# A change to a kernel

A Trainium2 kernel in raw Bass for eight cores. Each change is traced through the code before it is run; then its result is given, and at the end why.

## The inputs

From the reference program:

~~~python
D_MODEL = 2048
BATCH = 4
SEQ = 4096
DEPTH = 1
CONV_WIDTH = D_MODEL // 2
CONV_KERNEL = 31
ATTN_WIDTH = D_MODEL - CONV_WIDTH
N_HEADS = 16
HEAD_DIM = ATTN_WIDTH // N_HEADS
MIX_WIDTH = CONV_WIDTH + ATTN_WIDTH
DILATED_PATTERNS = ((128, 1), (512, 4), (2048, 16))
SPLITS = (CONV_WIDTH, CONV_WIDTH, CONV_WIDTH, ATTN_WIDTH, ATTN_WIDTH, ATTN_WIDTH, ATTN_WIDTH)
IN_WIDTH = sum(SPLITS)
SPLIT_POINTS = tuple(int(i) for i in np.cumsum(SPLITS)[:-1])
RMS_EPS = 1e-6
LN_EPS = 1e-5
MASK_VALUE = -1e30
def setup_inputs(seed: int = 0) -> dict:
    key = jax.random.key(seed)
    ks = jax.random.split(key, 13)
    f32 = jnp.float32
    nrm = lambda k, shape, scale: jax.random.normal(k, shape, f32) * scale
    return {
        "x": nrm(ks[0], (BATCH, SEQ, D_MODEL), 1.0),
        "norm_g": 1.0 + nrm(ks[1], (DEPTH, D_MODEL), 0.02),
        "w_in": nrm(ks[2], (DEPTH, D_MODEL, IN_WIDTH), D_MODEL ** -0.5),
        "conv_w": nrm(ks[3], (DEPTH, CONV_KERNEL, CONV_WIDTH), CONV_KERNEL ** -0.5),
        "conv_b": nrm(ks[4], (DEPTH, CONV_WIDTH), 0.01),
        "conv_norm_g": 1.0 + nrm(ks[5], (DEPTH, CONV_WIDTH), 0.02),
        "conv_norm_b": nrm(ks[6], (DEPTH, CONV_WIDTH), 0.01),
        "conv_pw_w": nrm(ks[7], (DEPTH, CONV_WIDTH, CONV_WIDTH), CONV_WIDTH ** -0.5),
        "conv_pw_b": nrm(ks[8], (DEPTH, CONV_WIDTH), 0.01),
        "q_norm_g": 1.0 + nrm(ks[9], (DEPTH, HEAD_DIM), 0.02),
        "k_norm_g": 1.0 + nrm(ks[10], (DEPTH, HEAD_DIM), 0.02),
        "w_out": nrm(ks[11], (DEPTH, MIX_WIDTH, D_MODEL), MIX_WIDTH ** -0.5),
    }
~~~

## The kernel

This version passes the check below. Parts that the changes do not touch are left out, as marked.

~~~python
import numpy as np
import ml_dtypes
from contextlib import ExitStack
import concourse.bass as bass
import concourse.mybir as mybir
from concourse.bass_utils import run_bass_kernel_spmd
F32 = mybir.dt.float32
BF16 = mybir.dt.bfloat16
ALU = mybir.AluOpType
AF = mybir.ActivationFunctionType
D = 2048
S = 4096
NB = 4
TPC = 2048
TB = 1024
IN_W = 7168
COL = dict(val=0, glu=1024, gate=2048, q=3072, k=4096, v=5120, bg=6144)
RMS_EPS = 1e-6
LN_EPS = 1e-5
SB_BASE = 16512
SB_END = 229344
NVT = 45
def by_place(ap):
    return ap.rearrange("p (r j) -> p r j", r=16)
def in_time(ap):
    return ap.rearrange("p (r j) -> p j r", r=16)
def by_time(ap):
    return ap.rearrange("p (j r) -> p r j", r=16)
def sl(start, count, step=1):
    return slice(start, start + (count - 1) * step + 1, step)
class Signal:
    def __init__(self, sem, step, known):
        self.sem, self.step, self.known = sem, step, known
        self.n, self.values = 0, {}
    def tick(self, *key):
        self.n += self.step
        self.values[key] = self.n
        return self.sem, self.step
    def at(self, *key):
        return self.sem, self.known.get(key, 1)
    def now(self):
        return self.sem, self.n
class Signals:
    def __init__(self, nc, es, known):
        self.nc, self.es, self.known, self.all = nc, es, known, {}
    def make(self, name, step=1):
        s = Signal(self.es.enter_context(self.nc.semaphore(name)), step, self.known.get(name, {}))
        self.all[name] = s
        return s
    def table(self):
        return {n: s.values for n, s in self.all.items()}
class Psum:
    def __init__(self, sg, known):
        self.full_sem = [sg.make(f"psum_full{u}").sem for u in range(12)]
        self.free_sem = [sg.make(f"psum_free{u}").sem for u in range(12)]
        self.before, self.place, self.known = [None] * 8, {}, known
        self.uses = [0] * 12
    def take(self, key, unit):
        banks = (unit,) if unit < 8 else (2 * unit - 16, 2 * unit - 15)
        held = {self.before[b] for b in banks if self.before[b]}
        self.uses[unit] += 1
        self.place[key] = (unit, self.uses[unit])
        for b in banks:
            self.before[b] = self.place[key]
        return [(self.free_sem[u], n) for u, n in sorted(held)]
    def unit(self, key):
        return (self.place.get(key) or self.known[key])[0]
    def filled(self, key):
        return self.full_sem[self.unit(key)], 1
    def freed(self, key):
        return self.free_sem[self.unit(key)], 1
    def full(self, key):
        unit, n = self.known.get(key, (8, 1))
        return self.full_sem[unit], n
    def done(self, key):
        unit, n = self.known.get(key, (8, 1))
        return self.free_sem[unit], n
class Mem:
    def __init__(self, nc):
        self.nc, self.n = nc, 0
    def at(self, name, shape, dt, off):
        self.n += 1
        size = int(np.prod(shape[1:])) * (2 if dt == BF16 else 4)
        end = off + (size + 31) // 32 * 32
        assert end <= SB_END, (name, end)
        return self.nc.alloc_sbuf_tensor_at(f"{name}_{self.n}", list(shape), dt, offset=off), end
def build_once(known, known_units):
    nc = bass.Bass("TRN2", target_bir_lowering=False)
    dt_in = lambda name, shape, dt=F32: nc.dram_tensor(name, list(shape), dt, kind="ExternalInput").ap()
    xe = dt_in("xe", [2 * TPC, D])
    gb = dt_in("gb", [128, D])
    w_in = dt_in("w_in", [D, IN_W])
    taps_d = dt_in("taps", [128, 8, 144])
    vecq_d = dt_in("vecq", [128, 3, 32])
    pwb_d = dt_in("pwb", [128, 8])
    qkg_d = dt_in("qkg", [128, 2])
    pw_d = dt_in("pw", [1024, 1024])
    w_out = dt_in("w_out", [D, D])
    flag_d = dt_in("flag", [128, 1])
    masks_d = dt_in("masks", [128, 4, 1024], BF16)
    ident_d = dt_in("ident", [128, 128], BF16)
    onesbd_d = dt_in("onesbd", [128, 128], BF16)
    onesq_d = dt_in("onesq", [128, 128], BF16)
    identq_d = dt_in("identq", [128, 32], BF16)
    out_d = nc.dram_tensor("out", [TPC, D], F32, kind="ExternalOutput").ap()
    kT_s = nc.dram_tensor("kT_s", [8, 128, 2 * TPC], BF16, kind="Internal").ap()
    v_s = nc.dram_tensor("v_s", [2 * TPC, 8, 132], BF16, kind="Internal").ap()
    h_s = nc.dram_tensor("h_s", [128, 16, TB], BF16, kind="Internal").ap()
    u_s = nc.dram_tensor("u_s", [2, 4, 32, 4, 264], BF16, kind="Internal").ap()
    sw_s = nc.dram_tensor("sw_s", [2, 4, 32, 4, 256], BF16, kind="Internal").ap()
    d_s = nc.dram_tensor("d_s", [4, 1, TB], F32, kind="Internal").ap()
    es = ExitStack()
    sg = Signals(nc, es, known)
    P = Psum(sg, known_units)
    mem = Mem(nc)
    pos = SB_BASE
    def keep(name, shape, dt):
        nonlocal pos
        t, pos = mem.at(name, shape, dt, pos)
        return t
    hTA = keep("hT", [128, 16, TB], BF16)
    wbuf, wpw = [], []
    for i in range(3):
        wpw.append(mem.at(f"wbufpw{i}", [128, 8, 1024], BF16, pos)[0])
        wbuf.append(keep(f"wbuf{i}", [128, 16, 512], BF16))
    hTB = mem.at("hTB", [128, 16, TB], BF16, pos)[0]
    mixT = keep("mixT", [128, 16, TB], BF16)
    ident = keep("ident", [128, 128], BF16)
    onesbd = keep("onesbd", [128, 128], BF16)
    onesq = keep("onesq", [128, 128], BF16)
    identq = keep("identq", [128, 32], BF16)
    taps = keep("taps", [128, 8, 144], BF16)
    vecq = keep("vecq", [128, 3, 32], F32)
    vec05 = keep("vec05", [128, 2, 32], F32)
    vec025 = keep("vec025", [128, 2, 32], F32)
    pwb05 = keep("pwb05", [128, 8], F32)
    qkg = keep("qkg", [128, 2], F32)
    flag = keep("flag", [128, 1], F32)
    u_tail = keep("u_tail", [128, 8, 4, 8], BF16)
    arena = pos
# ... lines 141 to 144 left out
    def region(specs, start):
        out, p = {}, start
        for name, count, shape, dt in specs:
            ts = []
            for i in range(count):
                t, p = mem.at(name + (str(i) if count > 1 else ""), shape, dt, p)
                ts.append(t)
            out[name] = ts if count > 1 else ts[0]
        return out, p
    NORM_SPEC = [("xt", 3, [128, D], F32), ("xn", 2, [128, D], BF16), ("gbt", 1, [128, D], F32), ("ss", 2, [128, 1], F32),
                 ("rs", 2, [128, 1], F32)]
    KV_SPEC = [("vnat", 1, [128, 8, 8, 2, 66], BF16), ("ksq", 2, [128, TB], BF16), ("kln", 2, [128, TB], F32),
# ... lines 157 to 160 left out
    cvy, py = region([("y", 1, [128, 32, 256], F32)], arena)
    y = cvy["y"]
    gth, pe_ = mem.at("gth", [128, TB], F32, py)
    cvb, pc = region([("ybf", 2, [128, 4, 256], BF16), ("ysq", 2, [128, 4, 256], BF16), ("th", 1, [128, TB], F32),
                      ("ubf", 2, [128, 4, 264], BF16), ("us", 2, [128, 4, 264], BF16), ("wt", 2, [128, 144, 32], BF16)], pe_)
    lnb, pl = region([("th2", 2, [128, 4, 256], F32), ("vp", 2, [128, 4, 256], F32), ("mean", 1, [128, 256], F32),
                      ("tmp", 1, [128, 256], F32), ("rstd", 1, [128, 256], F32), ("swb", 2, [128, 4, 256], BF16),
                      ("swT", 1, [128, 8, TB], BF16)], pe_)
    qb, pq = region([("qsq", 2, [128, TB], BF16), ("qln", 1, [128, TB], F32)], pl)
    assert max(pc, pq) <= SB_END - 8192
# ... lines 171 to 175 left out
    atb.update(atb2)
    assert pa <= SB_END - 8192
    PP = [nc.alloc_psum_tensor(f"PP{i}", [128, 1024], F32) for i in range(4)]
    PPb = [t.bitcast(BF16) for t in PP]
    def bank(b):
        return PP[b // 2][:, (b % 2) * 512:(b % 2) * 512 + 512]
    def bank_bf(b):
        return PPb[b // 2][:, (b % 2) * 1024:(b % 2) * 1024 + 1024].rearrange("p (c t) -> p c t", c=8)
    def pair(key):
        return PP[P.unit(key) - 8]
    consts_in = sg.make("consts_in", 16)
    vec05_made = sg.make("vec05_made")
    masks_in = sg.make("masks_in", 16)
    kv_w_in = [sg.make(f"kv_w_in{i}", 16) for i in range(4)]
    w_in_slot = [sg.make(f"w_in{i}", 16) for i in range(3)]
    x_in = [sg.make(f"x_in{i}", 16) for i in range(3)]
    gb_in = sg.make("gb_in", 16)
    s0_ss = sg.make("s0_ss")
    s0_ln = sg.make("s0_ln")
    s0_rs = sg.make("s0_rs")
    s0_xn = sg.make("s0_xn")
    ones_set = sg.make("ones_set")
    ksq_made = sg.make("ksq_made")
    kexp_made = sg.make("kexp_made")
    k_stored = [sg.make(f"k_stored{i}", 16) for i in range(2)]
    v_stored = sg.make("v_stored", 16)
    h_stored = sg.make("h_stored", 16)
    h_in = sg.make("h_in", 16)
    htail_made = sg.make("htail_made")
    u_made = sg.make("u_made")
    u_stored = sg.make("u_stored", 16)
    u_in = [sg.make(f"u_in{i}", 16) for i in range(2)]
    wt_made = sg.make("wt_made")
    taps_in = sg.make("taps_in", 16)
    taps_made = sg.make("taps_made")
    ybf_made = sg.make("ybf_made")
    ysq_made = sg.make("ysq_made")
    stat_added = sg.make("stat_added")
    var_made = sg.make("var_made")
    rstd_ln = sg.make("rstd_ln")
    rstd_made = sg.make("rstd_made")
    y_centred = sg.make("y_centred")
    y_scaled = sg.make("y_scaled")
    th2_made = sg.make("th2_made")
    vp_made = sg.make("vp_made")
    sw_stored = sg.make("sw_stored", 16)
    sw_in = sg.make("sw_in", 16)
    swish_made = sg.make("swish_made")
    gth_made = sg.make("gth_made")
    k_in = [sg.make(f"k_in{i}", 16) for i in range(2)]
    vt_in = [sg.make(f"vt_in{i}", 16) for i in range(2)]
    qsq_made = sg.make("qsq_made")
    qexp_made = sg.make("qexp_made")
    gate_tanh = sg.make("gate_tanh")
    mask_made = sg.make("mask_made")
    pv_made = sg.make("pv_made")
    den_in = sg.make("den_in", 16)
    rden_made = sg.make("rden_made")
    den_out = sg.make("den_out", 16)
    inv_in = sg.make("inv_in", 16)
    scale_made = sg.make("scale_made")
    mixb_made = sg.make("mixb_made")
    xr_in = [sg.make(f"xr_in{i}", 16) for i in range(3)]
    ot_made = sg.make("ot_made")
    ot_out = [sg.make(f"ot_out{i}", 16) for i in range(2)]
    loads = []
    for b in (2, 3):
        loads += [("conv", b, "val", 0), ("conv", b, "glu", 0), ("conv", b, "val", 1), ("conv", b, "glu", 1)]
        loads += [("conv", b, "gate", 0), ("conv", b, "gate", 1), ("attn", b, "q", 0), ("attn", b, "q", 1)]
        loads += [("conv", b, "pw", 0), ("attn", b, "bg", 0), ("attn", b, "bg", 1)]
        loads += [("out", b, "out", i) for i in range(4)]
    order = {k: n for n, k in enumerate(loads)}
    def weight(stage, blk, kind, i=0):
        n = order[stage, blk, kind, i]
        return (wpw if kind == "pw" else wbuf)[n % 3], w_in_slot[n % 3].at(n), n
    ORDER = (0, 1, 3, 2)
    HOF = {0: hTB, 1: hTA, 3: hTB, 2: hTA}
    def norm_sp(e):
        for n in range(32):
# ... lines 255 to 257 left out
            for h in range(2):
                rows = sl(blk * TB + 2 * tt + h, 64, 16)
                e.dma_start(out=nb["xt"][n % 3][64 * h:64 * h + 64, :], in_=xe[rows, :]
                            ).then_inc(*(x_in[n % 3].tick(n) if h else x_in[n % 3].tick(n, 0)))
            if n == 0:
                e.dma_start(out=nb["gbt"][:], in_=gb).then_inc(*gb_in.tick())
            if n >= 2:
                yield
    def norm_act(e):
        for it in range(34):
# ... lines 268 to 277 left out
            if it < 32:
# ... lines 279 to 282 left out
                e.activation(out=nb["xn"][i][:], in_=nb["xt"][it % 3][:], func=AF.Square,
                             accum_out=nb["ss"][i][:]).then_inc(*s0_ss.tick(it))
                e.wait_ge(*s0_ss.now())
                e.activation(out=nb["rs"][i][:], in_=nb["ss"][i][:], func=AF.Ln, bias=RMS_EPS,
                             scale=1.0 / D).then_inc(*s0_ln.tick(it))
                e.wait_ge(*s0_ln.now())
                e.activation(out=nb["rs"][i][:], in_=nb["rs"][i][:], func=AF.Exp, scale=-0.5).then_inc(*s0_rs.tick(it))
            yield
    def norm_dve(e):
        e.wait_ge(*gb_in.at())
        for it in range(34):
# ... lines 294 to 310 left out
        for it in range(34):
# ... lines 312 to 324 left out
    def norm_steps(bg, i, slot):
        if i == 0:
            count = 1 if slot < 15 else 0
        else:
            count = slot % 2 if i < 3 else 0
        for _ in range(count):
            next(bg, None)
    def kv_pe(e, i, bg):
        blk = ORDER[i]
        H = HOF[blk]
# ... lines 335 to 337 left out
        for tt in range(8):
            e.wait_ge(*P.done(("tr", 8 * i + tt, 0)))
            e.wait_ge(*P.done(("tr", 8 * i + tt, 1)))
            for cb in range(2):
                if i == 0 and tt == 0:
                    e.wait_ge(*kv_w_in[cb].at())
                key, b = ("v", blk, cb, tt), (2 * tt + cb) % 6
# ... lines 345 to 351 left out
        def proj(hp, half):
            key = ("k", blk, hp)
            if half == 0:
                if i == 0 and hp % 4 == 0:
                    e.wait_ge(*kv_w_in[2 + hp // 4].at())
                for s in P.take(key, 8 + hp % 2):
                    e.wait_ge(*s)
            for c in range(16):
                m = e.matmul(pair(key)[:, half * 512:half * 512 + 512], lhsT=wkv[2 + hp // 4][:, c, (hp % 4) * 128:(hp % 4) * 128 + 128],
                             rhs=H[:, c, half * 512:half * 512 + 512], start=(c == 0), stop=(c == 15))
            if half == 1:
                m.then_inc(*P.filled(key))
# ... lines 364 to 379 left out
    def kv_act(e, i, bg):
        blk = ORDER[i]
# ... lines 382 to 395 left out
        for hp in range(8):
# ... lines 397 to 403 left out
            if hp >= 2:
                e.wait_ge(*P.done(("k", blk, hp - 2)))
            elif i:
                e.wait_ge(*P.done(("k", ORDER[i - 1], hp + 6)))
            e.activation(out=kvb["kln"][j][:].rearrange("p (j r) -> p j r", r=16), in_=in_time(pair(kn)[:]), func=AF.Ln,
# ... lines 409 to 411 left out
    def kv_dve(e, i, bg):
        blk = ORDER[i]
        vnat = kvb["vnat"]
        ones_v = vnat[:].rearrange("p t g h e -> p (t g h) e")[:, :, 64:66]
        if i == 0:
            e.memset(ones_v, 1.0).then_inc(*ones_set.tick(0, 0))
            e.wait_ge(*ones_set.now())
            e.tensor_scalar(out=ones_v, in0=ones_v, scalar1=flag[:, 0:1], scalar2=None, op0=ALU.mult).then_inc(*ones_set.tick(0))
            for _ in range(3):
                next(bg)
        for tt in range(8):
            norm_steps(bg, i, tt)
            if tt == 0 and i:
                e.wait_ge(*v_stored.at(ORDER[i - 1]))
            if tt == 0 and i == 2:
                e.memset(ones_v, 1.0).then_inc(*ones_set.tick(2))
            key = ("v", blk, 1, tt)
# ... lines 429 to 431 left out
        for hp in range(8):
# ... lines 433 to 435 left out
            if hp >= 2:
                e.wait_ge(*k_stored[j].at(blk, hp - 2))
            elif i:
                e.wait_ge(*k_stored[j].at(ORDER[i - 1], hp + 6))
            e.scalar_tensor_tensor(out=kvb["kTo"][j][:].rearrange("p (j r) -> p j r", r=16), in0=in_time(pair(key)[:]),
# ... lines 441 to 447 left out
    def kv_sp(e, i, bg):
        blk = ORDER[i]
# ... lines 450 to 452 left out
        for tt in range(8):
            norm_steps(bg, i, tt)
            if i == 2:
                for half in range(2):
                    e.wait_ge(*P.done(("tr", 23, half)))
                e.dma_start(out=h_s[:, 2 * tt:2 * tt + 2], in_=hTB[:, 2 * tt:2 * tt + 2]
                            ).then_inc(*(h_stored.tick() if tt == 7 else h_stored.tick(tt)))
        for cb in range(2):
            e.wait_ge(*P.done(("v", blk, cb, 7)))
            e.wait_ge(*P.done(("v", blk, cb, 6)))
            e.wait_ge(*P.done(("v", blk, cb, 5)))
        for h in range(2):
            e.dma_start(out=v_s[blk * TB:(blk + 1) * TB].rearrange("(j t h) g e -> h j t (g e)", h=2, t=8)[h],
                        in_=kvb["vnat"][64 * h:64 * h + 64].rearrange("p t g h e -> p t (g h e)")
                        ).then_inc(*(v_stored.tick(blk) if h else v_stored.tick(blk, 0)))
        for hp in range(8):
            norm_steps(bg, i, 8 + hp)
            e.wait_ge(*P.done(("k", blk, hp)))
            e.dma_start(out=kT_s[hp, :, blk * TB:(blk + 1) * TB],
                        in_=kvb["kTo"][hp % 2][:]).then_inc(*k_stored[hp % 2].tick(blk, hp))
    def of_phase(ap, q):
        return ap.rearrange("p (s q j) -> p q j s", q=4, j=64)[:, q]
    def by_steps(ap):
        return ap.rearrange("p (j s) -> p s j", s=4)
    def conv_pe(e, blk):
        def proj(kind, c, u):
            wb, w_ok, n = weight("conv", blk, kind, c // 4)
            e.wait_ge(*w_ok)
            key = (kind, blk, c)
            for s in P.take(key, u):
                e.wait_ge(*s)
            for half in range(2):
                for ck in range(16):
                    m = e.matmul(pair(key)[:, half * 512:half * 512 + 512], lhsT=wb[:, ck, (c % 4) * 128:(c % 4) * 128 + 128],
                                 rhs=hTA[:, ck, half * 512:half * 512 + 512], start=(ck == 0), stop=(ck == 15))
            m.then_inc(*P.filled(key))
            w_last[n] = key
        def halo(wi):
            for kind, name, b in (("hv", "val", 4), ("hg", "glu", 5)):
                wb, w_ok, n = weight("conv", blk, name, wi)
                e.wait_ge(*w_ok)
                key = (kind, wi)
                for s in P.take(key, b):
                    e.wait_ge(*s)
                for j in range(4):
                    for ck in range(16):
                        m = e.matmul(bank(b)[:, 32 * j:32 * j + 32], lhsT=wb[:, ck, j * 128:(j + 1) * 128],
                                     rhs=htail[:, ck, :], start=(ck == 0), stop=(ck == 15))
                m.then_inc(*P.filled(key))
        def conv(c):
            key = ("cv", blk, c)
            for s in P.take(key, 10):
                e.wait_ge(*s)
            e.wait_ge(*u_in[c % 2].at(blk, c))
            e.wait_ge(*wt_made.at(blk, c))
            wt = cvb["wt"][c % 2][:].rearrange("k (x p) c -> k x (p c)", p=4)
            for g in range(4):
                for d in range(9):
                    m = e.matmul(pair(key)[:, 256 * g:256 * g + 256], lhsT=wt[:, 9 * g + d, :],
                                 rhs=cvb["us"][c % 2][:, g, 8 - d:264 - d], start=(d == 0), stop=(d == 8))
            m.then_inc(*P.filled(key))
        def stats(c):
            for kind, tile, ok, b in (("S", "ybf", ybf_made, 6), ("Q", "ysq", ysq_made, 7)):
                if c == 0:
                    for s in P.take((kind, blk), b):
                        e.wait_ge(*s)
                e.wait_ge(*ok.at(blk, c))
                for g in range(4):
                    m = e.matmul(bank(b)[:, 0:256], lhsT=onesq[:], rhs=cvb[tile][c % 2][:, g, :],
                                 start=(c == 0 and g == 0), stop=(c == 7 and g == 3))
                if c == 7:
                    m.then_inc(*P.filled((kind, blk)))
            if c < 7:
                m.then_inc(*stat_added.tick(blk, c))
        if blk == 2:
            e.wait_ge(*htail_made.at())
            halo(0)
        else:
            e.wait_ge(*h_in.at())
        for c in range(8):
            if blk == 2 and c == 4:
                halo(1)
            proj("val", c, 8)
            if c >= 5:
                proj("gate", c - 5, 10)
            proj("glu", c, 9)
            if c:
                conv(c - 1)
            if c >= 2:
                stats(c - 2)
        proj("gate", 3, 8)
        stats(6)
        proj("gate", 4, 9)
        conv(7)
        proj("gate", 5, 8)
        stats(7)
        proj("gate", 6, 9)
        proj("gate", 7, 10)
    def pw_pe(e, blk):
        wb, w_ok, n = weight("conv", blk, "pw")
        e.wait_ge(*w_ok)
        e.wait_ge(*sw_in.at(blk, 7))
        for co in range(8):
            key = ("pw", blk, co)
            for s in P.take(key, 10 + co % 2):
                e.wait_ge(*s)
            for half in range(2):
                for ci in range(8):
                    m = e.matmul(pair(key)[:, half * 512:half * 512 + 512], lhsT=wb[:, ci, co * 128:(co + 1) * 128],
                                 rhs=lnb["swT"][:, ci, half * 512:half * 512 + 512], start=(ci == 0), stop=(ci == 7))
            m.then_inc(*P.filled(key))
            w_last[n] = key
    def conv_act(e, blk):
        if blk == 2:
            e.wait_ge(*v_stored.at(2))
            e.wait_ge(*k_stored[0].at(2, 6))
            e.wait_ge(*k_stored[1].at(2, 7))
        else:
            e.wait_ge(*mixb_made.at(2, 7, 1))
        def squares(c):
            e.wait_ge(*P.done(("cv", blk, c)))
            if c >= 2:
                e.wait_ge(*stat_added.at(blk, c - 2))
            e.copy(out=cvb["ybf"][c % 2][:], in_=y[:, 4 * c:4 * c + 4, :]).then_inc(*ybf_made.tick(blk, c))
            e.activation(out=cvb["ysq"][c % 2][:], in_=y[:, 4 * c:4 * c + 4, :], func=AF.Square).then_inc(*ysq_made.tick(blk, c))
        def gate(c):
            e.wait_ge(*P.full(("gate", blk, c)))
            if c:
                e.wait_ge(*P.done(("gate", blk, c - 1)))
            e.activation(out=gth[:], in_=pair(("gate", blk, c))[:], func=AF.Tanh, scale=0.5).then_inc(*gth_made.tick(blk, c))
        for c in range(8):
            if c >= 5:
                gate(c - 5)
            if c:
                e.wait_ge(*u_made.at(blk, c - 1))
            if blk == 2 and c % 4 == 0:
                wi = c // 4
                e.wait_ge(*P.full(("hg", wi)))
                e.activation(out=cvb["th"][:, 0:128], in_=bank(5)[:, 0:128], func=AF.Tanh, scale=0.5).then_inc(*P.freed(("hg", wi)))
                e.wait_ge(*P.done(("hv", wi)))
            e.wait_ge(*P.full(("glu", blk, c)))
            e.activation(out=cvb["th"][:], in_=pair(("glu", blk, c))[:], func=AF.Tanh,
                         scale=0.5).then_inc(*P.freed(("glu", blk, c)))
            if c:
# ... lines 597 to 601 left out
        e.wait_ge(*P.done(("Q", blk)))
        e.activation(out=lnb["rstd"][:], in_=lnb["tmp"][:], func=AF.Ln, bias=LN_EPS).then_inc(*rstd_ln.tick(blk))
        e.wait_ge(*rstd_ln.now())
        e.activation(out=lnb["rstd"][:], in_=lnb["rstd"][:], func=AF.Exp, scale=-0.5).then_inc(*rstd_made.tick(blk))
        for c in range(8):
            i = c % 2
# ... lines 608 to 610 left out
            for g in range(4):
                n = 4 * c + g
                m = e.activation(out=lnb["th2"][i][:, g, :], in_=y[:, n, :], func=AF.Tanh, scale=vec05[:, 0, n:n + 1],
                                 bias=vec05[:, 1, n:n + 1])
            m.then_inc(*th2_made.tick(blk, c))
            for g in range(4):
                n = 4 * c + g
                m = e.activation(out=lnb["vp"][i][:, g, :], in_=y[:, n, :], func=AF.Identity, scale=vec025[:, 0, n:n + 1],
                                 bias=vec025[:, 1, n:n + 1])
            m.then_inc(*vp_made.tick(blk, c))
# ... lines 621 to 624 left out
    def conv_dve(e, blk):
# ... lines 626 to 629 left out
        def tap_weights(c):
            if c >= 2:
                e.wait_ge(*P.full(("cv", blk, c - 2)))
            e.tensor_tensor(out=cvb["wt"][c % 2][:], in0=identq[:].unsqueeze(1).to_broadcast([128, 144, 32]),
                            in1=taps[:, c, :].unsqueeze(2).to_broadcast([128, 144, 32]), op=ALU.mult).then_inc(*wt_made.tick(blk, c))
        def taken(c):
            e.wait_ge(*P.full(("cv", blk, c)))
            e.tensor_tensor(out=y[:, 4 * c:4 * c + 4, :], in0=pair(("cv", blk, c))[:].rearrange("p (g j) -> p g j", g=4),
                            in1=vecq[:, 0, 4 * c:4 * c + 4].unsqueeze(2).to_broadcast([128, 4, 256]),
                            op=ALU.add).then_inc(*P.freed(("cv", blk, c)))
        if blk == 2:
            e.wait_ge(*taps_made.at())
        tap_weights(0)
        tap_weights(1)
        def gated(c):
            e.wait_ge(*gth_made.at(blk, c))
            e.scalar_tensor_tensor(out=mixT[:, c, :], in0=gth[:], scalar=1.0, in1=pair(("gate", blk, c))[:],
                                   op0=ALU.add, op1=ALU.mult).then_inc(*P.freed(("gate", blk, c)))
        for c in range(8):
            ub = cvb["ubf"][c % 2]
            if blk == 2 and c == 5:
                e.wait_ge(*h_stored.at())
            if c >= 5:
                gated(c - 5)
            if blk == 2 and c % 4 == 0:
                wi = c // 4
                e.wait_ge(*P.done(("hg", wi)))
                e.wait_ge(*P.full(("hv", wi)))
                e.scalar_tensor_tensor(out=u_tail[:, c:c + 4].rearrange("p c q i -> p (c q i)"), in0=cvb["th"][:, 0:128],
                                       scalar=1.0, in1=bank(4)[:, 0:128], op0=ALU.add, op1=ALU.mult).then_inc(*P.freed(("hv", wi)))
            if c >= 2:
                e.wait_ge(*u_stored.at(blk, c - 2))
            elif blk == 3:
                e.wait_ge(*u_stored.at(2, c + 6))
            if blk == 2:
                e.wait_ge(*P.done(("hv", c // 4)))
            else:
                e.wait_ge(*u_made.at(2, c))
            e.tensor_copy(out=ub[:, :, 0:8], in_=u_tail[:, c])
            e.wait_ge(*P.done(("glu", blk, c)))
            for q in range(4):
                m = e.scalar_tensor_tensor(out=ub[:, q, 8:264].rearrange("p (j s) -> p j s", s=4), in0=of_phase(cvb["th"][:], q),
                                           scalar=1.0, in1=of_phase(pair(("val", blk, c))[:], q), op0=ALU.add, op1=ALU.mult)
                if q == 2:
                    m.then_inc(*u_made.tick(blk, c, 0))
            m.then_inc(*P.freed(("val", blk, c)))
            e.wait_ge(*P.done(("val", blk, c)))
            e.tensor_copy(out=u_tail[:, c], in_=ub[:, :, 256:264]).then_inc(*u_made.tick(blk, c))
            if c == 1 and blk == 3:
                e.wait_ge(*ot_out[0].at(2, 30))
                e.wait_ge(*ot_out[1].at(2, 31))
            if c:
                taken(c - 1)
            if 1 <= c < 7:
                tap_weights(c + 1)
        gated(3)
        gated(4)
        taken(7)
        gated(5)
        mean, rstd, tmp = lnb["mean"], lnb["rstd"], lnb["tmp"]
        e.wait_ge(*P.full(("S", blk)))
        e.wait_ge(*P.full(("Q", blk)))
        e.tensor_scalar(out=mean[:], in0=bank(6)[:, 0:256], scalar1=1.0 / 1024, scalar2=None,
                        op0=ALU.mult).then_inc(*P.freed(("S", blk)))
        e.wait_ge(*P.done(("S", blk)))
        e.tensor_tensor(out=tmp[:], in0=mean[:], in1=mean[:], op=ALU.mult).then_inc(*var_made.tick(blk))
        e.wait_ge(*var_made.now())
        e.scalar_tensor_tensor(out=tmp[:], in0=bank(7)[:, 0:256], scalar=1.0 / 1024, in1=tmp[:], op0=ALU.mult,
                               op1=ALU.subtract).then_inc(*P.freed(("Q", blk)))
        def each(ap):
            return ap[:].unsqueeze(1).to_broadcast([128, 4, 256])
        def scaled(c):
            yc = y[:, 4 * c:4 * c + 4, :]
            e.tensor_tensor(out=yc, in0=yc, in1=each(mean), op=ALU.subtract).then_inc(*y_centred.tick(blk, c))
            e.wait_ge(*y_centred.now())
            if c == 0:
                e.wait_ge(*rstd_made.at(blk))
            e.tensor_tensor(out=yc, in0=yc, in1=each(rstd), op=ALU.mult).then_inc(*y_scaled.tick(blk, c))
        scaled(0)
        for c in range(8):
            i = c % 2
            if c < 7:
                scaled(c + 1)
            e.wait_ge(*vp_made.at(blk, c))
            e.wait_ge(*th2_made.at(blk, c))
            if c >= 2:
                e.wait_ge(*sw_stored.at(blk, c - 2))
            e.scalar_tensor_tensor(out=lnb["swb"][i][:], in0=lnb["th2"][i][:], scalar=1.0, in1=lnb["vp"][i][:], op0=ALU.add,
                                   op1=ALU.mult).then_inc(*swish_made.tick(blk, c))
            if c in (1, 3):
                gated(6 + c // 2)
            if c >= 5:
                q_dve(e, blk, c - 5)
    def pw_dve(e, blk):
        for c in range(8):
            e.wait_ge(*P.done(("gate", blk, c)))
        for co in range(8):
            key = ("pw", blk, co)
            e.wait_ge(*P.full(key))
            for q in range(4):
                out = mixT[:, co, :].rearrange("p (s q j) -> p q s j", q=4, j=64)[:, q]
                m = e.scalar_tensor_tensor(out=out, in0=by_steps(pair(key)[:, 256 * q:256 * q + 256]), scalar=pwb05[:, co:co + 1],
                                           in1=out, op0=ALU.add, op1=ALU.mult)
            m.then_inc(*P.freed(key))
    def conv_sp(e, blk):
        for c in range(8):
            us = cvb["us"][c % 2]
            e.wait_ge(*u_made.at(blk, c))
            if c >= 2:
                e.wait_ge(*u_in[c % 2].at(blk, c - 2))
            elif blk == 3:
                e.wait_ge(*u_in[c % 2].at(2, c + 6))
            e.dma_start(out=u_s[c % 2].rearrange("g c q j -> (g c) q j"), in_=cvb["ubf"][c % 2][:]).then_inc(*u_stored.tick(blk, c))
            e.wait_ge(*u_stored.now())
            if c >= 2:
                e.wait_ge(*P.full(("cv", blk, c - 2)))
            for q in range(4):
                e.dma_start(out=us[32 * q:32 * q + 32], in_=u_s[c % 2, :, :, q, :].rearrange("g c j -> c g j")
                            ).then_inc(*(u_in[c % 2].tick(blk, c) if q == 3 else u_in[c % 2].tick(blk, c, q)))
        for c in range(8):
            e.wait_ge(*swish_made.at(blk, c))
            if c >= 2:
                e.wait_ge(*sw_in.at(blk, c - 2))
            elif blk == 3:
                e.wait_ge(*sw_in.at(2, c + 6))
            e.dma_start(out=sw_s[c % 2].rearrange("q c g j -> (q c) g j"), in_=lnb["swb"][c % 2][:]).then_inc(*sw_stored.tick(blk, c))
            e.wait_ge(*sw_stored.now())
            for g in range(4):
                e.dma_start(out=lnb["swT"][32 * g:32 * g + 32, c, :].rearrange("p (q j) -> p q j", q=4),
                            in_=sw_s[c % 2, :, :, g, :].rearrange("q c j -> c q j")
                            ).then_inc(*(sw_in.tick(blk, c) if g == 3 else sw_in.tick(blk, c, g)))
    def q_pe(e, blk):
        def proj(hp, half):
            wb, w_ok, n = weight("attn", blk, "q", hp // 4)
            key = ("q", blk, hp)
            if half == 0:
                e.wait_ge(*w_ok)
                for s in P.take(key, 8 + hp % 2):
                    e.wait_ge(*s)
            for c in range(16):
                m = e.matmul(pair(key)[:, half * 512:half * 512 + 512], lhsT=wb[:, c, (hp % 4) * 128:(hp % 4) * 128 + 128],
                             rhs=hTA[:, c, half * 512:half * 512 + 512], start=(c == 0), stop=(c == 15))
            if half == 1:
                m.then_inc(*P.filled(key))
                w_last[n] = key
        proj(0, 0)
        proj(0, 1)
        for hp in range(8):
            if hp < 7:
                proj(hp + 1, 0)
            key = ("qn", blk, hp)
            for s in P.take(key, 10):
                e.wait_ge(*s)
            e.wait_ge(*qsq_made.at(blk, hp))
            for half in range(2):
                m = e.matmul(pair(key)[:, half * 512:half * 512 + 512], lhsT=onesbd[:],
                             rhs=qb["qsq"][hp % 2][:, half * 512:half * 512 + 512], start=True, stop=True)
            m.then_inc(*P.filled(key))
            if hp < 7:
                proj(hp + 1, 1)
    def q_act(e, blk, hp):
        key, qn, i = ("q", blk, hp), ("qn", blk, hp), hp % 2
        e.wait_ge(*P.full(key))
        if hp >= 2:
            e.wait_ge(*P.full(("qn", blk, hp - 2)))
        e.activation(out=qb["qsq"][i][:], in_=pair(key)[:], func=AF.Square).then_inc(*qsq_made.tick(blk, hp))
        e.wait_ge(*P.full(qn))
        if hp:
            e.wait_ge(*P.done(("q", blk, hp - 1)))
        e.activation(out=qb["qln"][:], in_=pair(qn)[:], func=AF.Ln, bias=RMS_EPS, scale=1.0 / 64).then_inc(*P.freed(qn))
        e.wait_ge(*P.done(qn))
        e.activation(out=qb["qln"][:], in_=qb["qln"][:], func=AF.Exp, scale=-0.5).then_inc(*qexp_made.tick(blk, hp))
    def q_dve(e, blk, hp):
        key = ("q", blk, hp)
        e.wait_ge(*qexp_made.at(blk, hp))
        e.scalar_tensor_tensor(out=mixT[:, 8 + hp, :], in0=pair(key)[:], scalar=qkg[:, 0:1], in1=qb["qln"][:],
                               op0=ALU.mult, op1=ALU.mult).then_inc(*P.freed(key))
    NSTEP = 48
    LAG = 2
    def step_of(k):
        return k // 6, k % 6 // 3, (2, 1, 0)[k % 3]
    def queries(ap, c):
        return ap.rearrange("p (s c v j) -> p c s v j", s=4, c=2, v=2)[:, c]
    def sums(ap):
        return ap.rearrange("p (s v j) -> p s v j", s=4, v=2)
    def units(c, pat):
        every = slice(0, 4)
# ... lines 817 to 828 left out
    def attn_pe(e, blk):
        def scores(k):
# ... lines 831 to 836 left out
            if k == 0:
                e.wait_ge(*P.done(("q", blk, 6)))
                e.wait_ge(*P.done(("q", blk, 7)))
            last = [None, None]
            for at in units(c, pat):
                col, n, k0, step, _, ss, vs, js = at
                for h in range(2):
                    hb = 64 * h
                    last[h] = e.matmul(pair(("s", blk, k, h))[:, col:col + n],
                                       lhsT=atb["kTw"][hp % 2][hb:hb + 64, sl(k0, 128, step)],
                                       rhs=queries(mixT[hb:hb + 64, 8 + hp, :], c)[:, ss, vs, js], start=True, stop=True)
            for h in range(2):
                last[h].then_inc(*P.filled(("s", blk, k, h)))
        def values(k):
            hp, c, pat = step_of(k)
            if k % 6 == 0:
                e.wait_ge(*vt_in[hp % 2].at(blk, hp))
            for h in range(2):
# ... lines 855 to 860 left out
                for u, at in enumerate(todo):
                    col, n, _, _, tile, ss, vs, js = at
                    m = e.matmul(sums(bank(4 + h))[:, ss, vs, js],
                                 lhsT=atb["vt"][hp % 2][:, tile, 2 * h:2 * h + 128],
                                 rhs=atb["pt"][(2 * k + h) % 6][:, col:col + n],
                                 start=(pat == 2 and u == 0), stop=(pat == 0 and u == len(todo) - 1), skip_group_check=True)
                m.then_inc(*(P.filled(key) if pat == 0 else pv_made.tick(blk, k, h)))
        def gate(k):
            hp, part = k // 6, k % 6
# ... lines 870 to 889 left out
    def acc_of(hp, h):
        return atb["acc"][hp % 2 * 2 + h]
    def half_of(ap, c):
        return ap.rearrange("p (s c x) -> p c s x", s=4, c=2)[:, c]
    def attn_act(e, blk):
        e.wait_ge(*P.done(("pw", blk, 6)))
        e.wait_ge(*P.done(("pw", blk, 7)))
        for k in range(NSTEP + LAG):
            for h in range(2):
                if k < NSTEP:
                    key = ("s", blk, k, h)
                    e.wait_ge(*P.full(key))
                    if k >= 3:
                        hp, c, pat = step_of(k - 3)
                        e.wait_ge(*(P.full(("o", blk, hp, h, c)) if pat == 0 else pv_made.at(blk, k - 3, h)))
                    e.activation(out=atb["pt"][(2 * k + h) % 6][:], in_=pair(key)[:], func=AF.Exp,
                                 scale=0.125).then_inc(*P.freed(key))
                if h == 0 and k >= LAG and (k - LAG) % 3 == 2:
                    hp, c, _ = step_of(k - LAG)
                    key = ("o", blk, hp, 0, c)
# ... lines 910 to 912 left out
                    e.copy(out=half_of(acc_of(hp, 0)[:], c), in_=bank(4).rearrange("p (s x) -> p s x", s=4)).then_inc(*P.freed(key))
            if k % 3 == 0 and k:
                hp, half = (k - 3) // 6, (k - 3) % 6 // 3
                key = ("bg", blk, hp, half)
# ... lines 917 to 921 left out
    def attn_dve(e, blk):
        if blk == 2:
            e.wait_ge(*masks_in.at())
        for k in range(NSTEP + LAG + 8):
            for h in range(2):
                if k < NSTEP:
# ... lines 928 to 930 left out
                    e.tensor_tensor(out=p[:], in0=p[:], in1=masks[:, (2 + c, 1, 0)[pat], :],
                                    op=ALU.mult).then_inc(*mask_made.tick(blk, k, h))
                if h == 0 and LAG <= k < NSTEP + LAG and (k - LAG) % 3 == 2:
                    hp, c, _ = step_of(k - LAG)
                    key = ("o", blk, hp, 1, c)
# ... lines 936 to 944 left out
            if k >= 15 and k % 6 == 3:
# ... lines 946 to 948 left out
                e.scalar_tensor_tensor(out=inv[:], in0=atb["sgb"][hp % 2][:], scalar=0.5, in1=inv[:], op0=ALU.mult,
                                       op1=ALU.mult).then_inc(*scale_made.tick(blk, hp))
                e.wait_ge(*scale_made.now())
                for h in range(2):
                    rows = slice(64 * h, 64 * h + 64)
# ... lines 954 to 961 left out
    def attn_sp(e, blk):
        e0 = blk * TB
        lo = e0 - 2 * TB
        def load_k(hp):
            e.dma_start(out=atb["kTw"][hp % 2][:], in_=kT_s[hp, :, lo:e0 + TB]).then_inc(*k_in[hp % 2].tick(blk, hp))
# ... lines 967 to 991 left out
        for hp in range(8):
            i = hp % 2
            for h in range(2):
                e.wait_ge(*P.done(("o", blk, hp, h, 1)))
                row = 64 - h
                e.dma_start(out=atb["den"][i][:, h, :], in_=acc_of(hp, h)[row:row + 1, :].rearrange("o (p x) -> o p x", x=8)
                            ).then_inc(*(den_in.tick(blk, hp) if h else den_in.tick(blk, hp, 0)))
            if hp + 2 < 8:
                load_k(hp + 2)
# ... lines 1001 to 1005 left out
            if hp:
                e.wait_ge(*mixb_made.at(blk, hp - 1, 1))
            e.wait_ge(*den_out.now())
            for h in range(2):
                e.dma_start(out=atb["inv"][64 * h:64 * h + 64, :], in_=d_s[2 * i + h].partition_broadcast(64)
                            ).then_inc(*(inv_in.tick(blk, hp) if h else inv_in.tick(blk, hp, 0)))
            if hp + 2 < 8:
                load_v(hp + 2, 1)
# ... lines 1014 to 1037 left out
    def out_dve(e, blk):
        for n in range(32):
            key = ("out", blk, n)
            e.wait_ge(*xr_in[n % 3].at(blk, n))
            if n >= 2:
                e.wait_ge(*ot_out[n % 2].at(blk, n - 2))
            e.wait_ge(*P.full(key))
            e.tensor_tensor(out=otb["ot"][n % 2][:], in0=bank(n % 6), in1=otb["xr"][n % 3][:],
                            op=ALU.add).then_inc(*P.freed(key))
    def out_sp(e, blk):
        def load(n):
            if n >= 3:
                e.wait_ge(*P.done(("out", blk, n - 3)))
            for h in range(2):
                rows = sl(blk * TB + 2 * (n % 8) + h, 64, 16)
                key = (blk, n) if h else (blk, n, 0)
                e.dma_start(out=otb["xr"][n % 3][64 * h:64 * h + 64, :],
                            in_=xe[rows, n // 8 * 512:n // 8 * 512 + 512]).then_inc(*xr_in[n % 3].tick(*key))
# ... lines 1056 to 1059 left out
        if blk == 2:
            e.wait_ge(*P.full(("bg", 2, 7, 1)))
            for half in range(2):
                e.dma_start(out=hTA[:, 8 * half:8 * half + 8], in_=h_s[:, 8 * half:8 * half + 8]
                            ).then_inc(*(h_in.tick() if half else h_in.tick(0)))
        for n in range(32):
            if n + 1 < 32:
# ... lines 1067 to 1074 left out
    with es, nc.Block() as block:
        @block.tensor
        def _(e):
            e.wait_ge(*vec05_made.at())
            norm = norm_pe(e)
            for i in range(4):
                kv_pe(e, i, norm)
            for blk in (2, 3):
                conv_pe(e, blk)
                q_pe(e, blk)
                pw_pe(e, blk)
                attn_pe(e, blk)
                out_pe(e, blk)
        @block.scalar
        def _(e):
            for n, (dst, src) in enumerate(((ident, ident_d), (onesbd, onesbd_d), (onesq, onesq_d), (identq, identq_d),
                                            (vecq, vecq_d), (pwb05, pwb_d), (qkg, qkg_d), (flag, flag_d))):
                e.dma_start(out=dst[:], in_=src).then_inc(*(consts_in.tick() if n == 7 else consts_in.tick(n)))
            norm = norm_act(e)
            for i in range(4):
# ... lines 1095 to 1102 left out
        def _(e):
# ... lines 1104 to 1106 left out
            e.tensor_scalar(out=vec05[:], in0=vecq[:, 1:3, :], scalar1=0.5, scalar2=None, op0=ALU.mult).then_inc(*vec05_made.tick())
            e.wait_ge(*vec05_made.now())
            norm = norm_dve(e)
            for i in range(4):
# ... lines 1111 to 1145 left out
        def _(e):
            norm = norm_sp(e)
            next(norm)
            for i in range(4):
                kv_sp(e, i, norm)
            for blk in (2, 3):
                conv_sp(e, blk)
                attn_sp(e, blk)
                out_sp(e, blk)
            e.wait_ge(*ot_out[0].now())
            e.wait_ge(*ot_out[1].now())
    return nc, sg.table(), P.place
def build_program():
    _, known, units = build_once({}, {})
    return build_once(known, units)[0]
def _masks():
# ... lines 1162 to 1176 left out
    for c in range(2):
        places = np.array([4 * (u // 2) + 2 * c + u % 2 for u in range(8)])
        r8, j8 = np.repeat(places, 8)[None, :], np.tile(np.arange(8), 8)[None, :]
        r16, j16 = np.repeat(places, 16)[None, :], np.tile(np.arange(16), 8)[None, :]
# ... lines 1181 to 1185 left out
def _taps(w):
    a = np.zeros((4, 32, 8, 4, 9, 4), np.float32)
    wg = w.reshape(31, 8, 4, 32)
    for q in range(4):
        for d in range(9):
            for p in range(4):
                k = 30 - (4 * d + p - q)
                if 0 <= k <= 30:
                    a[q, :, :, :, d, p] = wg[k].transpose(2, 0, 1)
    return np.ascontiguousarray(a.reshape(128, 8, 144))
def _consts():
    bf = ml_dtypes.bfloat16
    onesbd = np.zeros((128, 128), np.float32)
    onesbd[:64, :64] = 1
    onesbd[64:, 64:] = 1
    return dict(masks=_masks().astype(bf), ident=np.eye(128, dtype=np.float32).astype(bf),
                onesbd=onesbd.astype(bf), onesq=np.kron(np.eye(4, dtype=np.float32), np.ones((32, 32), np.float32)).astype(bf),
                identq=np.tile(np.eye(32, dtype=np.float32), (4, 1)).astype(bf))
def kernel(x, norm_g, w_in, conv_w, conv_b, conv_norm_g, conv_norm_b, conv_pw_w, conv_pw_b,
# ... lines 1205 to 1207 left out
    cq = lambda v: np.tile(f(v)[0].reshape(32, 32).T, (4, 1))
    cm = lambda v: np.ascontiguousarray(f(v)[0].reshape(8, 128).T)
    shared = dict(
# ... lines 1211 to 1215 left out
        qkg=np.ascontiguousarray(np.stack([np.tile(f(q_norm_g)[0], 2), np.tile(f(k_norm_g)[0], 2)], axis=1)),
# ... lines 1217 to 1237 left out
~~~

## The check

Each version is built for the chip and then run in the instruction-level simulator with its race detector on. The run must end, and the outputs must be finite and agree with the reference within bounds. A version can fail by a data race, a semaphore race, a deadlock, NaN or inf, wrong values, a read of memory that it has not written, or a refusal by the build. The simulator fills memory that was never written with NaN and refuses most reads of bytes that still belong to an earlier tile.

## Change 1, to the kernel above

~~~diff
--- before.py
+++ after.py
@@ -106,8 +106,6 @@
     kT_s = nc.dram_tensor("kT_s", [8, 128, 2 * TPC], BF16, kind="Internal").ap()
     v_s = nc.dram_tensor("v_s", [2 * TPC, 8, 132], BF16, kind="Internal").ap()
     h_s = nc.dram_tensor("h_s", [128, 16, TB], BF16, kind="Internal").ap()
-    u_s = nc.dram_tensor("u_s", [2, 4, 32, 4, 264], BF16, kind="Internal").ap()
-    sw_s = nc.dram_tensor("sw_s", [2, 4, 32, 4, 256], BF16, kind="Internal").ap()
     d_s = nc.dram_tensor("d_s", [4, 1, TB], F32, kind="Internal").ap()
     es = ExitStack()
     sg = Signals(nc, es, known)
@@ -203,7 +201,6 @@
     h_in = sg.make("h_in", 16)
     htail_made = sg.make("htail_made")
     u_made = sg.make("u_made")
-    u_stored = sg.make("u_stored", 16)
     u_in = [sg.make(f"u_in{i}", 16) for i in range(2)]
     wt_made = sg.make("wt_made")
     taps_in = sg.make("taps_in", 16)
@@ -218,7 +215,6 @@
     y_scaled = sg.make("y_scaled")
     th2_made = sg.make("th2_made")
     vp_made = sg.make("vp_made")
-    sw_stored = sg.make("sw_stored", 16)
     sw_in = sg.make("sw_in", 16)
     swish_made = sg.make("swish_made")
     gth_made = sg.make("gth_made")
@@ -658,9 +654,9 @@
                 e.scalar_tensor_tensor(out=u_tail[:, c:c + 4].rearrange("p c q i -> p (c q i)"), in0=cvb["th"][:, 0:128],
                                        scalar=1.0, in1=bank(4)[:, 0:128], op0=ALU.add, op1=ALU.mult).then_inc(*P.freed(("hv", wi)))
             if c >= 2:
-                e.wait_ge(*u_stored.at(blk, c - 2))
+                e.wait_ge(*u_in[c % 2].at(blk, c - 2))
             elif blk == 3:
-                e.wait_ge(*u_stored.at(2, c + 6))
+                e.wait_ge(*u_in[c % 2].at(2, c + 6))
             if blk == 2:
                 e.wait_ge(*P.done(("hv", c // 4)))
             else:
@@ -713,7 +709,7 @@
             e.wait_ge(*vp_made.at(blk, c))
             e.wait_ge(*th2_made.at(blk, c))
             if c >= 2:
-                e.wait_ge(*sw_stored.at(blk, c - 2))
+                e.wait_ge(*sw_in.at(blk, c - 2))
             e.scalar_tensor_tensor(out=lnb["swb"][i][:], in0=lnb["th2"][i][:], scalar=1.0, in1=lnb["vp"][i][:], op0=ALU.add,
                                    op1=ALU.mult).then_inc(*swish_made.tick(blk, c))
             if c in (1, 3):
@@ -736,28 +732,20 @@
             us = cvb["us"][c % 2]
             e.wait_ge(*u_made.at(blk, c))
             if c >= 2:
-                e.wait_ge(*u_in[c % 2].at(blk, c - 2))
-            elif blk == 3:
-                e.wait_ge(*u_in[c % 2].at(2, c + 6))
-            e.dma_start(out=u_s[c % 2].rearrange("g c q j -> (g c) q j"), in_=cvb["ubf"][c % 2][:]).then_inc(*u_stored.tick(blk, c))
-            e.wait_ge(*u_stored.now())
-            if c >= 2:
                 e.wait_ge(*P.full(("cv", blk, c - 2)))
-            for q in range(4):
-                e.dma_start(out=us[32 * q:32 * q + 32], in_=u_s[c % 2, :, :, q, :].rearrange("g c j -> c g j")
-                            ).then_inc(*(u_in[c % 2].tick(blk, c) if q == 3 else u_in[c % 2].tick(blk, c, q)))
+            for g in range(4):
+                for q in range(4):
+                    last = g == 3 and q == 3
+                    e.dma_start(out=us[32 * q:32 * q + 32, g, :], in_=cvb["ubf"][c % 2][32 * g:32 * g + 32, q, :]
+                                ).then_inc(*(u_in[c % 2].tick(blk, c) if last else u_in[c % 2].tick(blk, c, g, q)))
         for c in range(8):
             e.wait_ge(*swish_made.at(blk, c))
-            if c >= 2:
-                e.wait_ge(*sw_in.at(blk, c - 2))
-            elif blk == 3:
-                e.wait_ge(*sw_in.at(2, c + 6))
-            e.dma_start(out=sw_s[c % 2].rearrange("q c g j -> (q c) g j"), in_=lnb["swb"][c % 2][:]).then_inc(*sw_stored.tick(blk, c))
-            e.wait_ge(*sw_stored.now())
             for g in range(4):
-                e.dma_start(out=lnb["swT"][32 * g:32 * g + 32, c, :].rearrange("p (q j) -> p q j", q=4),
-                            in_=sw_s[c % 2, :, :, g, :].rearrange("q c j -> c q j")
-                            ).then_inc(*(sw_in.tick(blk, c) if g == 3 else sw_in.tick(blk, c, g)))
+                for q in range(4):
+                    last = g == 3 and q == 3
+                    e.dma_start(out=lnb["swT"][32 * g:32 * g + 32, c, 256 * q:256 * q + 256],
+                                in_=lnb["swb"][c % 2][32 * q:32 * q + 32, g, :]
+                                ).then_inc(*(sw_in.tick(blk, c) if last else sw_in.tick(blk, c, g, q)))
     def q_pe(e, blk):
         def proj(hp, half):
             wb, w_ok, n = weight("attn", blk, "q", hp // 4)
~~~

### Trace

1. Inventory, in diff order.
   - DRAM tensors `u_s` and `sw_s` go.
   - Semaphores `u_stored` and `sw_stored` go.
   - In `conv_dve`, the wait before refilling `ubf[c%2]` moves from `u_stored` to `u_in[c%2]`, keys (blk, c-2) and (2, c+6).
   - In `conv_dve`, the wait before refilling `swb[c%2]` moves from `sw_stored` to `sw_in`, key (blk, c-2).
   - In `conv_sp`, first loop: the `u_in` waits and the DRAM bounce go. 16 DMAs copy `ubf` to `us`, and the wait on `cv` c-2 stays.
   - In `conv_sp`, second loop: the `sw_in` waits and the bounce go. 16 DMAs copy `swb` to `swT`.

2. Removed names. The printed uses of `u_s`, `sw_s`, `u_stored` and `sw_stored` are all in the changed hunks. `conv_act` and `attn_sp` are partly left out, so unseen uses cannot be excluded from print. No printed line still names them.

3. Does the u layout survive? Old: `u_s[g, c, q, j]` received `ubf[32g+c, q, j]`, and `us[32q+c, g, j]` read it. New: `us[32 * q:32 * q + 32, g, :]` takes `ubf[32 * g:32 * g + 32, q, :]`, which is the same map. Each side is 32 partitions by 264 bf16 (528 bytes), with partitions in dim 0. Pairs (0,0) to (3,3) cover all 128 partitions and four columns of `us`. The shapes agree and both operands are SBUF, which a DMA may read and write.

4. Does the swish layout survive? Old: `sw_s[q, c, g, j]` was `swb[32q+c, g, j]`, landing at `swT[32g+c, chunk, 256q+j]`. New source is `swb[32q:32q+32, g, :]`; destination is partitions 32g with columns 256q to 256q+255. It is identical, with 256 elements on each side.

5. Counts on `u_in`. Each c now ticks 16 times by 16, so slot 0 reads 256 after c=0, 512 after c=2 and 1024 after c=6. Block 3 ends at 2048. Only the final tick stores the key `(blk, c)`; the others store four-part keys. `at` uses the recorded table from the first build, so PE waits 256, 512 and so on. The full sum is required, so no partial set satisfies it by itself. The Trainium skill does not give a largest semaphore value.

6. Can increments of c+2 meet PE's wait for c on `u_in`? At c=2, SP issues into slot 0 after `u_made(2,2)`. DVE ticks that after `e.wait_ge(*u_in[c % 2].at(blk, c - 2))`, at value 256, so every c=0 DMA has finished. Slot 1 has its own semaphore. For block 3, c=0 follows the wait for (2,6), value 1024. At most one group per semaphore is in flight, so it closes.

7. Is `us` rewritten while PE reads it? At c=2 SP keeps `P.full(("cv", blk, 0))`, and that matmul group is the reader. At c=7 it waits for `cv` 5, the same slot. In block 3, c=0 and c=1, SP has already passed `attn_sp` and `out_sp` of block 2, which wait on `o` and `out` results that PE produces after `cv` 7. Closed.

8. Could the new DVE wait on `u_in` form a cycle? DVE at c=2 has passed `taken(0)`, executed at c=1, which needs `cv` 0 full, so `u_in[0]` already reached 256. At c=7, `taken(5)` ran at c=6 and covers `u_in(5)`. The wait adds no dependency that was not already met. No deadlock arises here.

9. The `ubf` bytes are reused by `lnb`. From `pe_`, `ubf` occupies 12288 to 16512 and `us` 16512 to 20736; `vp` occupies 8192 to 16384 and `mean` starts at 16384. DVE writes `mean` after S and Q are full; PE issued `stats(7)` after `conv(7)`, which waited for `u_in[1]` of c=7, and `conv(6)` covered the other slot. The direct reads of `ubf` have therefore ended before the arithmetic that overlays them. ACT's `vp` comes after `rstd_ln`, which needs `Q` done. Closed.

10. Now `sw_in`, which is one semaphore: `sw_in = sg.make("sw_in", 16)`. Values in block 2 are 256 for c=0, 512 for c=1, 768 for c=2 and 2048 for c=7. Block 3 ends at 4096. The final PE wait, `sw_in.at(blk, 7)`, is the total issued to that point, so every DMA must have landed. That consumer closes.

11. Does DVE's wait for c-2 identify those DMAs? First trips: c=0 and c=1 have no slot wait, so DVE ticks `swish_made` 0 and then 1. SP issues 16 DMAs for c=0 and, after `swish_made(1)`, 16 for c=1; no wait on `sw_in` remains between them. At c=2 DVE runs `e.wait_ge(*sw_in.at(blk, c - 2))`, a wait for 256, with up to 512 increments in flight.
   Fifteen finished DMAs of c=0 and 16 increments of c=1 also total 256. DVE would then overwrite `swb[0]` while the sixteenth c=0 DMA may still read it.

12. Does anything order the c=1 increments after the c=0 ones? Both groups are issued by SP. The Trainium skill's page on DMA says completion is not FIFO per issuing engine, and that two in-flight DMAs sharing a semaphore let a wait pass on the later one's increments. Issue order does not close it. DVE's path to c=2 runs through `vp_made`, `th2_made` and `scaled`, none of which depends on `sw_in`.

13. Middle and last trips. At c=5 DVE waits 1024 for c=3, having itself released c=4 by `swish_made(4)`, and only c=2 was confirmed (and with the same ambiguity). At c=7 it waits 1536 for c=5 while c=6 adds toward 1792. The pattern holds from c=2 to c=7 in both blocks.

14. What did the earlier code have here? DVE waited on `sw_stored`, and SP ran `e.wait_ge(*sw_stored.now())` after each store, so only one store was ever in flight when DVE's value was met. SP's own wait on `sw_in(c-2)`, value 64 at c=2, did allow the c=1 loads to be outstanding. That wait sat on the issuing engine after both groups were issued. That the version passes leaves some doubt about how strictly the checker treats increments from one queue. The new wait is on another engine, concurrent with SP's issue. The printed cross-engine waits on `k_stored[j]`, `ot_out[n % 2]` and now `u_in[c % 2]` use one semaphore per slot.

15. Other effects on `swT`: each c writes its own chunk, and pw of block 2 has read them all before block 3. The start of `attn_sp` is left out, so its waits before reusing the arena cannot be judged.

16. Weighing: layouts, the `u_in` path and the buffer overlays close. The fault found is the shared `sw_in`, where c-1's increments can satisfy the wait meant for c-2, first at c=2 of block 2. The possible overwrite of `swb` follows from that ambiguous wait, so the semaphore race ranks ahead of the data race. The forecast is a semaphore race, with the doubt from step 14 kept.

Verdict before the run: it fails with a semaphore race (chance of passing: 32 in 100).

### Result

The version failed with a semaphore race.

~~~text
SemaphoreRace: DVE (I-14570) waits for semaphore $167 sw_in >= 256, which can be met by SP (I-16253) (incremented it to 16), SP (I-16254) (incremented it to 32), SP (I-16255) (incremented it to 48), SP (I-16256) (incremented it to 64), SP (I-16257) (incremented it to 80), SP (I-16258) (incremented it to 96), SP (I-16259) (incremented it to 112), SP (I-16260) (incremented it to 128), SP (I-16261) (incremented it to 144), SP (I-16262) (incremented it to 160), SP (I-16263) (incremented it to 176), SP (I-16264) (incremented it to 192), SP (I-16265) (incremented it to 208), SP (I-16266) (incremented it to 224), SP (I-16267) (incremented it to 240), SP (I-16268) (incremented it to 256) and also by SP (I-16259) (incremented it to 112), SP (I-16260) (incremented it to 128), SP (I-16261) (incremented it to 144), SP (I-16262) (incremented it to 160), SP (I-16263) (incremented it to 176), SP (I-162
~~~

## Trying a fix

Step 11 found it. `sw_in >= 256` is DVE's wait at c=2; I-16253 to I-16268 are chunk 0's copies. The cut second list starts at I-16259, so chunk 1 likely supplies the rest. SP must confirm each group before issuing the next, as the removed `sw_stored` wait did.

~~~diff
--- before.py
+++ after.py
@@ -747,4 +747,5 @@
                                 in_=lnb["swb"][c % 2][32 * q:32 * q + 32, g, :]
                                 ).then_inc(*(sw_in.tick(blk, c) if last else sw_in.tick(blk, c, g, q)))
+            e.wait_ge(*sw_in.now())
     def q_pe(e, blk):
         def proj(hp, half):
~~~

SP waits for 256, 512 and so on after each group of 16, so chunk c+1's increments are ordered after all those DVE counts for chunk c. The last wait also ends the `swb` reads before `attn_sp`. SP waits only on copies already issued, so no cycle forms. The direct copies stay. Remaining risks are a hidden fault around `u_in` or left-out arena reuse, and the larger total of 4096; steps 6 to 9 hold, which favours passing. Chance of passing: 87 in 100.

The patched version passed the check.

The run confirms that the ordered groups pass in the simulator; the patched version was not run on a chip. The wait cures the fault but adds more order than needed: the copies of c and c+1 no longer overlap. "SP must confirm" is too strong, since one `sw_in` per slot, as `u_in[c % 2]` has, would serve for DVE's wait, with PE then waiting on both slots. "as the removed `sw_stored` wait did" is loose: `e.wait_ge(*sw_stored.now())` counted each store, and did not itself count the loads on `sw_in`.

## Why change 1 failed

The deciding rule is on the Trainium skill's page on DMA: completion is not FIFO per issuing engine, so two DMAs in flight on one semaphore can let the earlier one's wait pass early. Before the change, `sw_stored` protected the refill of `swb`: SP waited for each store before going on.

A chip would be exposed too: DVE could rewrite `swb[0]` while a c=0 copy still reads it (not run).

The trace in hindsight. Steps 11 and 12 decided it. Recounted, 256, 512, 1024 and 1536 hold. The pass of the patched version, which keeps the direct copies and the `u_in` path, supports steps 3, 4 and 6 to 9 in the simulator. Step 14's doubt, how strictly increments from one queue are treated, is settled for this wait: the printed part of the message names SP increments alone. Why SP's own earlier wait on the shared `sw_in` passed is not shown by the message. Steps 2 and 15 rest partly on left-out lines.

To carry over. When a buffer-reuse wait moves to another semaphore, as here when a DRAM bounce and its issuer-side waits are removed, check whether later DMAs can add to that semaphore with nothing ordering their increments after the wait or after the increments that it counts. If they can, an intermediate count does not say which DMAs have finished.
